# A change to a kernel

A Trainium2 kernel in Tile. Each change is traced through the code before it is run; then its result is given, and at the end why.

## The inputs

From the reference program:

~~~python
D_MODEL = 1024
BATCH = 1
SEQ = 1024
DEPTH = 1
CHUNK = 64
N_META = 16
N_HEADS = 8
HEAD_DIM = 64
V_HEAD_DIM = 2 * HEAD_DIM
ATT_QK = N_HEADS * 2 * HEAD_DIM
ATT_V = N_HEADS * V_HEAD_DIM
CONV_CH = D_MODEL
CONV_K = 31
D_FF = 2816
FFN_CONV_K = 3
QB = 128
NEG_INF = -1e30
IN_COLS = 2 * ATT_QK + ATT_V + 2 * CONV_CH + 2 * D_MODEL
kernel_name = "hybrid_diffattn_conformer_conv_stream_block"
_drawn_inputs = setup_inputs
def setup_inputs(seed: int = 0) -> dict:
    key = jax.random.key(seed)
    ks = jax.random.split(key, 24)
    f32 = jnp.float32
    nrm = lambda k, shape, scale: (jax.random.normal(k, shape, f32) * scale)
    gain = lambda k, shape: 1.0 + 0.05 * jax.random.normal(k, shape, f32)
    L = DEPTH
    return {
        "x": nrm(ks[0], (BATCH, SEQ, D_MODEL), 1.0),
        "meta_tokens": nrm(ks[1], (N_META, D_MODEL), 0.5),
        "norm_mix_w": gain(ks[2], (L, D_MODEL)),
        "w_in": nrm(ks[3], (L, D_MODEL, IN_COLS), D_MODEL ** -0.5),
        "lambda_q1": nrm(ks[4], (L, HEAD_DIM), 0.1),
        "lambda_k1": nrm(ks[5], (L, HEAD_DIM), 0.1),
        "lambda_q2": nrm(ks[6], (L, HEAD_DIM), 0.1),
        "lambda_k2": nrm(ks[7], (L, HEAD_DIM), 0.1),
        "subln_w": gain(ks[8], (L, V_HEAD_DIM)),
        "conv_dw_w": nrm(ks[9], (L, CONV_K, CONV_CH), CONV_K ** -0.5),
        "conv_dw_b": nrm(ks[10], (L, CONV_CH), 0.02),
        "conv_ln_w": gain(ks[11], (L, CONV_CH)),
        "conv_ln_b": nrm(ks[12], (L, CONV_CH), 0.02),
        "w_conv_out": nrm(ks[13], (L, CONV_CH, D_MODEL), CONV_CH ** -0.5),
        "w_out": nrm(ks[14], (L, D_MODEL, D_MODEL), D_MODEL ** -0.5),
        "norm_ffn_w": gain(ks[15], (L, D_MODEL)),
        "w_up": nrm(ks[16], (L, D_MODEL, 2 * D_FF), D_MODEL ** -0.5),
        "ffn_dw_w": nrm(ks[17], (L, FFN_CONV_K, 2 * D_FF), FFN_CONV_K ** -0.5),
        "ffn_dw_b": nrm(ks[18], (L, 2 * D_FF), 0.02),
        "w_down": nrm(ks[19], (L, D_FF, D_MODEL), D_FF ** -0.5),
        "norm_final_w": gain(ks[20], (D_MODEL,)),
    }
def setup_inputs(seed=0):
    import zlib
    import numpy as np
    out = dict(_drawn_inputs(seed))
    spreads = {}
    factors = {'lambda_k1': 4.194,
     'lambda_q2': 4.465,
     'conv_dw_b': 4.839,
     'conv_ln_w': 2.966,
     'conv_ln_b': 8.0,
     'ffn_dw_b': 4.263,
     'subln_w': 3.628,
     'norm_ffn_w': 2.941}
    for name, (base, spread) in spreads.items():
        noise = np.random.default_rng([zlib.crc32(name.encode()), seed]).standard_normal(out[name].shape)
        drawn = base * np.exp(spread * noise) if base else spread * noise
        out[name] = __import__('jax').numpy.asarray(drawn.astype(out[name].dtype))
    for name, factor in factors.items():
        out[name] = (out[name] * factor).astype(out[name].dtype)
    return out
~~~

## The kernel

This version passes the check below. Parts that the changes do not touch are left out, as marked.

~~~python
from contextlib import ExitStack
from functools import partial
import concourse.bass as bass
import concourse.tile as tile
from concourse import mybir
from concourse._compat import with_exitstack
from concourse.masks import make_identity
F32 = mybir.dt.float32
F32R = mybir.dt.float32r
AF = mybir.ActivationFunctionType
ALU = mybir.AluOpType
AX = mybir.AxisListType
PSUM = bass.MemoryType.PSUM
DRAM = bass.MemoryType.DRAM
P = 128
D = 1024
KT = 8
WARM = 18
T = 1040
NM = 16
T0 = 14
TN = T - T0
S = 1024
H = 8
HD = 64
CK = 31
FT = 22
LAMBDA_INIT = 0.2
CH_ALL = [(0, 348), (348, 346), (694, 346)]
# ... lines 30 to 45 stand in the diff
DIRECT = 2
W_LATER = 300
GROUPS = [3, 4, 4]
AHEAD, BEFORE = 5, 3
@with_exitstack
def trunk_kernel(
    ctx: ExitStack,
    tc: tile.TileContext,
    x: bass.AP,
    xT: bass.AP,
    w_in: bass.AP,
# ... lines 57 to 66 left out
):
    nc = tc.nc
    cpool = ctx.enter_context(tc.tile_pool(name="cpool", bufs=1, reuse_waits="tile"))
    wpool = ctx.enter_context(tc.tile_pool(name="wpool", bufs=1, reuse_waits="tile"))
    dpool = ctx.enter_context(tc.tile_pool(name="dpool", bufs=1, space=DRAM))
    def const(shape, name, dt=F32):
        return cpool.tile(shape, dt, tag=name, name=name)
    u_d = [dpool.tile([P, T], F32, tag=f"u_d{i}", name=f"u_d{i}") for i in range(H)]
    b12_d = [dpool.tile([P, KT // 2, T // 2], F32, tag=f"b12_d{i}", name=f"b12_d{i}") for i in range(2)]
    st_d = dpool.tile([P, TN], F32, tag="st_d", name="st_d")
    conv_d = [dpool.tile([P, TN], F32, tag=f"conv_d{i}", name=f"conv_d{i}") for i in range(H)]
    sga_d = [dpool.tile([P, TN], F32, tag=f"sga_d{i}", name=f"sga_d{i}") for i in range(H)]
    h_d = [dpool.tile([P, S], F32, tag=f"h_d{i}", name=f"h_d{i}") for i in range(KT)]
    a_d = [dpool.tile([P, S], F32, tag=f"a_d{i}", name=f"a_d{i}") for i in range(FT)]
    matt_d = [dpool.tile([P, S], F32, tag=f"matt_d{i}", name=f"matt_d{i}") for i in range(H)]
    sgc_d = [dpool.tile([P, TN], F32, tag=f"sgc_d{i}", name=f"sgc_d{i}") for i in range(H)]
# ... lines 83 to 85 left out
    nc.scalar.copy(ones_r, ones)
    ident = const([P, P], "ident")
    make_identity(nc, ident)
# ... lines 89 to 94 left out
    def load_w(src, later):
        raw = wpool.tile([P, KT * P], F32, tag="wraw", name="wraw", bufs=2)
        nc.sync.dma_start(raw, src)
        hi = wpool.tile([P, KT, P], F32R, tag="whi", name="whi", bufs=3)
        lo = wpool.tile([P, KT, P], F32R, tag="wlo", name="wlo", bufs=3)
        rv = raw.rearrange("p (k c) -> p k c", k=KT)
        tc.cur_priority += later
        nc.scalar.copy(hi, rv)
        nc.vector.tensor_tensor(out=lo, in0=rv, in1=hi.bitcast(F32), op=ALU.subtract)
        tc.cur_priority -= later
        return hi, lo
    class Weights:
        def __init__(self, srcs):
            self.srcs, self.ready, self.later = list(srcs), [], W_LATER
# ... lines 109 to 114 stand in the diff
            w = self.ready.pop(0)
            while self.srcs and len(self.ready) < 2:
                self.ahead()
            return w
    def mm3(ps, lh, ll, rh, rl, start, stop, on=False):
        nc.tensor.matmul(ps, lh, rh, start=start, stop=False, skip_group_check=on)
        nc.tensor.matmul(ps, lh, rl, start=False, stop=False, skip_group_check=on)
        nc.tensor.matmul(ps, ll, rh, start=False, stop=stop, skip_group_check=on)
    def proj(ps, w, xh, xl, o, n):
        for _ in projg(ps, w, xh, xl, o, n):
            pass
    def projg(ps, w, xh, xl, o, n):
        for k in range(KT):
            lo = xl[k] if isinstance(xl, list) else xl[:, k, :]
            mm3(ps, w[0][:, k, :], w[1][:, k, :], xh[:, k, o:o + n], lo[:, o:o + n],
                k == 0, k == KT - 1)
            if k % 2 and k < KT - 1:
                yield
    def rstd(dst, src, eps, n):
        nc.scalar.activation(dst, src, AF.Ln, bias=eps, scale=1.0 / n)
        nc.scalar.activation(dst, dst, AF.Exp, scale=-0.5)
    pa = ctx.enter_context(ExitStack())
    xnp = pa.enter_context(tc.tile_pool(name="xnp", bufs=1, side="right", reuse_waits="tile"))
    p1 = ctx.enter_context(ExitStack())
    ps_1 = p1.enter_context(tc.tile_pool(name="ps_1", bufs=4, space=PSUM))
    xh = xnp.tile([P, KT, T], F32R, tag="xh", name="xh")
    xl = xnp.tile([P, KT, T], F32R, tag="xl", name="xl")
    KH, HT, NH = KT // 2, T // 2, T // 4
    def quarter(f, t):
        return [x[:, KH * f:KH * f + KH, HT * t:HT * t + HT] for x in (xh, xl)]
# ... lines 145 to 147 left out
    def split(hi, lo, src):
        nc.scalar.copy(hi, src)
        nc.vector.tensor_tensor(out=lo, in0=src, in1=hi.bitcast(F32), op=ALU.subtract)
    def move(dst, src):
        nc.sync.dma_start(dst.bitcast(F32), src.bitcast(F32))
    warm = two("warm")
    for _ in range(WARM):
        nc.tensor.matmul(warm[:, 0, 0:P], ones, ones, start=True, stop=True)
    gate_tiles = [(40 + i, sga_d[i]) for i in range(H)] + [(48 + i, sgc_d[i]) for i in range(H)]
    weights = Weights([w_in[t] for t, _ in gate_tiles[:FIRST]])
# ... lines 158 to 161 left out
    taps = xnp.tile([P, KT, CK], F32, tag="taps", name="taps")
    tab = xnp.tile([P, KT, CK // 2 + 1], F32, tag="tab", name="tab")
    qm = xnp.tile([P, H, NM], F32, tag="qm", name="qm")
    km = xnp.tile([P, H, NM], F32, tag="km", name="km")
    vm = xnp.tile([P, H, NM], F32, tag="vm", name="vm")
    def gate(bank, w, dst, at):
        for c, (o, n) in enumerate(CH_OUT):
            ps = bank("ps_g")
            yield from projg(ps[:, :n], w, xh, xl, o, n)
            tg = tanhs[:, (at + c) % 2, :n]
            nc.scalar.activation(tg, ps[:, :n], AF.Tanh, scale=0.5)
            nc.sync.dma_start(dst[:, o - T0:o - T0 + n], tg)
# ... lines 174 to 180 stand in the diff
            for gi, (o, n) in enumerate(((0, 384), (384, 384), (768, 272))):
                tiles = []
                for t in range(o, o + n, P):
                    r = min(P, T - t)
                    xt = toks.tile([P, D], F32, tag="xt", name="xt", bufs=9)
                    nc.sync.dma_start(xt[:r], x[t:t + r, :])
                    tiles.append((t, r, xt))
                if gi == 0:
                    for _ in range(2):
                        weights.ahead()
                for t, r, xt in tiles:
                    c = rt[:r, t // P:t // P + 1]
                    nc.scalar.activation(toks.tile([P, D], F32, tag="sq", name="sq", bufs=3)[:r], xt[:r], AF.Square, accum_out=c)
                    nc.gpsimd.tensor_scalar(c, c, 1.0 / D, 1e-6, op0=ALU.mult, op1=ALU.add)
                    nc.gpsimd.tensor_tensor(out=c, in0=c, in1=half[:r], op=ALU.pow)
                    nc.vector.tensor_scalar(xt[:r], xt[:r], c, None, op0=ALU.mult)
                for k in range(KT):
                    if k % 2 == 0:
                        ps = two("ps_x")
                    xn = ps[:, k % 2, :]
                    for t, r, xt in tiles:
                        nc.tensor.transpose(xn[:, t - o:t - o + r], xt[:r, P * k:P * k + P], ident[:r, :r])
                    xn = xn[:, :n]
                    nw = pv[:, k:k + 1]
# ... lines 205 to 211 stand in the diff
        for part, d in zip(b12, b12_d):
            move(d, part)
        for i, (_, dst) in enumerate(gate_tiles[:FIRST]):
            for _ in gate(lambda name: two(name)[:, 0, :], weights(), dst, i):
# ... lines 216 to 222 stand in the diff
                    split(t[0][:, k], t[1][:, k], x_)
                else:
                    t4.append(x_)
        for k, x_ in enumerate(t4):
            split(b12[0][:, k], b12[1][:, k], x_)
        t4 = b12
    norm_ffn, norm_fin, ln_w, ln_b, dw_b = (pv[:, 8 * i:8 * i + 8] for i in range(1, 6))
    nc.sync.dma_start(taps, dww)
    nc.vector.tensor_scalar(taps, taps, 0.5, None, op0=ALU.mult)
    nc.vector.tensor_tensor(out=tab[:, :, 0:CK // 2], in0=taps[:, :, 0:CK - 1:2], in1=taps[:, :, 1:CK:2], op=ALU.add)
    nc.vector.tensor_copy(tab[:, :, CK // 2:], taps[:, :, CK - 1:CK])
# ... lines 234 to 237 left out
    lam_in = wx.tile([P, 4, P], F32, tag="s3", name="lam_in")[:, :, 0:HD]
    nc.sync.dma_start(lam_in, lam4)
    lam_p = lam_in[:, 0:2, :]
    nc.vector.tensor_tensor(out=lam_p, in0=lam_p, in1=lam_in[:, 2:4, :], op=ALU.mult)
# ... lines 242 to 244 left out
    neglam = const([P, 1], "neglam")
    nc.vector.tensor_tensor(out=neglam, in0=lam_s[:, 1:2], in1=lam_s[:, 0:1], op=ALU.subtract)
    nc.vector.tensor_scalar(neglam, neglam, -LAMBDA_INIT, None, op0=ALU.add)
    subs = const([P, 1], "subs")
    nc.vector.tensor_scalar(subs, pv[:, 48:49], 0.5 * (1.0 - LAMBDA_INIT), None, op0=ALU.mult)
    Z = CK - 1 - T0
    def conv(i, pool):
        n, m = TN // 2, TN // 2 + CK // 2
        tc.cur_priority += LATER
        u = pool.tile([P, Z + T], F32, tag="u", name="u")
        nc.gpsimd.memset(u[:, 0:Z], 0.0)
# ... lines 256 to 263 stand in the diff
        nc.vector.tensor_tensor(out=d1, in0=pair[:, 0:m, 0], in1=od[:, 0:m], op=ALU.subtract)
        nc.vector.tensor_tensor(out=d2, in0=pair[:, 1:m, 0], in1=od[:, 0:m - 1], op=ALU.subtract)
        tc.cur_priority -= LATER
        yield
        def tap(out, src, k, w, add):
            nc.vector.scalar_tensor_tensor(out=out, in0=src[:, k:k + n], scalar=w, in1=add,
                                           op0=ALU.mult, op1=ALU.add)
        work = [(t, od, k, tab[:, i, k:k + 1], t) for k in range(1, CK // 2 + 1)]
        for k in range(CK // 2 + 1):
            work.append((acc[:, 0, :], d1, k, taps[:, i, 2 * k:2 * k + 1], t if k == 0 else acc[:, 0, :]))
            if k < CK // 2:
                work.append((acc[:, 1, :], d2, k, taps[:, i, 2 * k + 1:2 * k + 2], t))
        while work:
            tc.cur_priority += LATER
            tap(*work.pop(0))
            tc.cur_priority -= LATER
            yield
# ... lines 281 to 286 left out
    def convs(which, pool):
        for i in which:
            yield from conv(i, pool)
    op1 = p1.enter_context(tc.tile_pool(name="op1", bufs=1, reuse_waits="tile"))
    slots = [0]
    def sparts(src):
        slots[0] += 1
        pool, tag, bufs = (wx, "x", 1) if slots[0] % 4 == 0 else (wpool, "", 3)
        hi = pool.tile([P, KT, P], F32R, tag=f"w{tag}hi", name="whi", bufs=bufs)
        lo = pool.tile([P, KT, P], F32R, tag=f"w{tag}lo", name="wlo", bufs=bufs)
        split(hi, lo, src)
        return [[hi[:, f:f + KH], lo[:, f:f + KH]] for f in (0, KH)]
    def sums(ta, tb):
        tc.cur_priority += W_LATER
        raws = []
        for t in (ta, tb):
            raw = wpool.tile([P, KT * P], F32, tag="wraw", name="wraw", bufs=2)
            nc.sync.dma_start(raw, w_in[t])
            raws.append(raw.rearrange("p (k c) -> p k c", k=KT))
        r1, r2 = raws
        (a11, a12), (a21, a22) = ([r[:, f:f + KH] for f in (0, KH)] for r in raws)
        f = {}
        f["a11"], f["a12"] = sparts(r1)
        tc.cur_priority -= W_LATER
        yield f
        tc.cur_priority += W_LATER
        s3 = wx.tile([P, KH, P], F32, tag="s3", name="s3")
        nc.vector.tensor_tensor(out=s3, in0=a11, in1=a21, op=ALU.subtract)
        nc.vector.tensor_tensor(out=a21, in0=a21, in1=a22, op=ALU.add)
        nc.vector.tensor_tensor(out=a11, in0=a21, in1=a11, op=ALU.subtract)
# ... lines 317 to 344 left out
        ps = two("ps_1")
# ... lines 346 to 348 left out
        f, ps, c11 = state
# ... lines 350 to 366 left out
        f, ps, other, c11, c12, c22 = state
# ... lines 368 to 385 left out
    done = [0]
    def side():
        done[0] += 1
        if done[0] > 8:
            for _ in range(3):
                next(early, None)
    order = [16, 8, 0]
    for i in range(1, H):
        order += [gate_tiles[FIRST + i - 1][0], 16 + i, 8 + i, i]
    order += [t for t, _ in gate_tiles[FIRST + H - 1:]]
    weights = Weights([w_in[t] for t in order] + [w_co[i] for i in range(KT)] + 2 * [w_o[i] for i in range(KT)])
    nxt = sums(*jobs[0][:2])
    first = next(nxt)
    for _ in nxt:
        pass
    state = begun(first)
    for n, job in enumerate(jobs):
        nxt = sums(*jobs[n + 1][:2]) if n + 1 < len(jobs) else iter(())
        f = next(nxt, None)
        state = grown(state, nxt, side)
        ahead = begun(f) if f else None
        job[2](*ended(state, nxt, side))
        state = ahead
    for _ in range(2):
        weights.ahead()
    for _ in early:
        pass
    p1.close()
    for part, d in zip(b12, b12_d):
        move(part, d)
    pm = ctx.enter_context(ExitStack())
    ps_m = pm.enter_context(tc.tile_pool(name="ps_m", bufs=2, space=PSUM))
    pt_a = ctx.enter_context(ExitStack())
    sp = pt_a.enter_context(tc.tile_pool(name="sp", bufs=1, reuse_waits="tile"))
    ps_s = pt_a.enter_context(tc.tile_pool(name="ps_s", bufs=2, space=PSUM))
    ps_t = pt_a.enter_context(tc.tile_pool(name="ps_t", bufs=1, space=PSUM))
    def bank(name, parts=P):
        return ps_m.tile([P, 512], F32, tag="bank", name=name)
    def tbank(name, tag="pt"):
        return ps_t.tile([P, 512], F32, tag=tag, name=name)
    R = [slice(0, HD), slice(HD, P)]
    def pair(name):
        return [sp.tile([P, T], F32R, tag=f"{name}{m}", name=f"{name}{m}", bufs=1) for m in range(2)]
    def key(kh, kl, w, o, n):
        ps = bank("ps_k")
        yield from projg(ps[:, :n], w, xh, xl, o, n)
        nc.scalar.copy(kh[0][:, o:o + n], ps[:, :n])
        nc.vector.tensor_tensor(out=kl[0][:, o:o + n], in0=ps[:, :n],
                                in1=kh[0][:, o:o + n].bitcast(F32), op=ALU.subtract)
        yield
    def key_twice(i, kh, kl):
        nc.gpsimd.tensor_tensor(out=km[:, i, :], in0=kh[0][:, 0:NM].bitcast(F32),
                                in1=kl[0][:, 0:NM].bitcast(F32), op=ALU.add)
        for k in (kh, kl):
# ... lines 440 to 483 stand in the diff
        nc.tensor.matmul(ps, qs, kh[m][:, k0:k0 + n], start=True, stop=False)
        nc.tensor.matmul(ps, qs, kl[m][:, k0:k0 + n], start=False, stop=True)
    M3 = [slice(32 * i, 32 * i + NM) for i in range(3)]
    def stack(dst, his, src):
        lo = ({0, 1, 2} - set(his)).pop()
        for i in his:
# ... lines 490 to 498 stand in the diff
                    t = 4 * b + c
                    nc.tensor.transpose(ps[:, c * P:(c + 1) * P], vt[:, NM + t * P:NM + (t + 1) * P], ident)
                src = ps.rearrange("p (c e) -> p c e", c=4)
                hi, lo = vh[:, 4 * b:4 * b + 4, :], vl[:, 4 * b:4 * b + 4, :]
            else:
                nc.tensor.transpose(ps[:NM, 0:P], vt[:, 0:NM], ident)
                stack(v3, (0, 1), ps[:NM, 0:P])
# ... lines 506 to 514 stand in the diff
            qk = (kh, kl, qq)
            mx = ap.tile([P, 4], F32, tag="mx", name="mx", bufs=3)
# ... lines 517 to 524 stand in the diff
                for m in range(2):
                    scores(ps[:, m, :max(L, 256)], m, q, 0, max(L, 256), *qk)
                nc.vector.memset(ps[0:HD, :, L - HD:L], NEG)
                nc.vector.tensor_reduce(out=mx[:, 0:2], in_=ps[:, :, :L], axis=AX.X, op=ALU.max, negate=True)
                for m in range(2):
                    nc.scalar.activation(p[m][:, :L], ps[:, m, :L], AF.Exp, bias=mx[:, m:m + 1],
                                         accum_out=sm[:, m:m + 1])
            else:
                for m in range(2):
                    n = L // 2 if L <= 1024 else 392
                    ps = ps_s.tile([P, 2, 512], F32, tag="s", name="ps_s")
                    for c in range(2):
                        scores(ps[:, c, :n], m, q, c * n, n, *qk)
                    if L <= 1024:
                        nc.vector.memset(ps[0:HD, 1, n - HD:n], NEG)
                        nc.vector.tensor_reduce(out=mx[:, m:m + 1], in_=ps[:, :, :n], axis=AX.XY,
                                                op=ALU.max, negate=True)
                    else:
                        r = L - 2 * n
                        p2 = tbank("ps_s2")
                        scores(p2[:, :r], m, q, 2 * n, r, *qk)
                        nc.vector.memset(p2[0:HD, r - HD:r], NEG)
# ... lines 547 to 553 left out
                    if L > 1024:
                        nc.scalar.activation(p[m][:, 2 * n:L], p2[:, :r], AF.Exp, bias=mx[:, m:m + 1],
                                             accum_out=sm[:, 2 + m:3 + m])
                if L > 1024:
# ... lines 558 to 560 left out
            nc.vector.tensor_tensor(out=rc[:, 1:2], in0=rc[:, 1:2], in1=neglam, op=ALU.mult)
            nc.scalar.activation(p[0][:, :L], p[0][:, :L], AF.Copy, scale=rc[:, 0:1])
            nc.vector.scalar_tensor_tensor(out=p[0][:, :L], in0=p[1][:, :L], scalar=rc[:, 1:2],
                                           in1=p[0][:, :L], op0=ALU.mult, op1=ALU.add)
            prob[j] = p[0]
        def turned(g, b):
            a = prob[2 * g], prob[2 * g + 1]
            pt = tbank("pt")
            if b < 0:
                for c in range(2):
                    nc.tensor.transpose(pt[:NM, c * P:(c + 1) * P], a[c][:, 0:NM], ident)
                stack(a3, (0, 2), pt[:NM, :2 * P])
                return
            else:
                for kk in range(2):
                    kt = 2 * b + kk
                    for c in range(2):
                        dst = pt[:, (2 * kk + c) * P:(2 * kk + c + 1) * P]
                        if kt <= 2 * g + c:
                            nc.tensor.transpose(dst, a[c][:, NM + kt * P:NM + (kt + 1) * P], ident)
                        else:
                            nc.scalar.activation(dst, ident, AF.Copy, scale=0.0)
                src = pt
                hi = ap.tile([P, 512], F32R, tag="ah", name="ah", bufs=2)
                lo = ap.tile([P, 512], F32R, tag="al", name="al", bufs=2)
            nc.scalar.copy(hi, src)
            nc.vector.tensor_tensor(out=lo, in0=src, in1=hi.bitcast(F32), op=ALU.subtract)
            part[g, b] = hi, lo
        def weighted(g, b):
            if b < 0:
                out[g] = tbank("po", "po")
# ... lines 592 to 619 stand in the diff
                nc.tensor.matmul(ps[:, c, :], ones_r, sqh[:, sl], start=True, stop=False)
                nc.tensor.matmul(ps[:, c, :], ones_r, sql[:, sl], start=False, stop=True)
# ... lines 622 to 647 stand in the diff
            if i % 2 == 0:
                two = ps_s.tile([P, 2, 512], F32, tag="s", name=name)
            ps = two[:, i % 2, :n]
            nc.tensor.matmul(ps, ones, st[:, o:o + n], start=True, stop=True)
# ... lines 652 to 658 stand in the diff
        nc.sync.dma_start(st, st_d)
        yield
        mean = sp.tile([P, 2, TN // 2], F32, tag="acc", name="mean", bufs=1).rearrange("p c n -> p (c n)")
        lnsums(st, "mean", lambda ps, o, n: nc.scalar.activation(mean[:, o:o + n], ps, AF.Copy, scale=1.0 / D))
        yield
        st = sp.tile([P, Z + T], F32, tag="u", name="st2", bufs=1)[:, :TN]
        for k in range(KT):
            c = row(k)
            nc.vector.tensor_tensor(out=c, in0=c, in1=mean, op=ALU.subtract)
            nc.sync.dma_start(conv_d[k], c)
            nc.scalar.activation(c if k else st, c, AF.Square)
            if k:
# ... lines 671 to 676 stand in the diff
        for m in range(2):
            for h in range(H):
                r = slice(HD * m, HD * m + HD)
# ... lines 680 to 686 stand in the diff
        nc.scalar.activation(e2, e2, AF.Exp)
        nc.vector.tensor_reduce(out=m2, in_=e2, axis=AX.X, op=ALU.add)
        nc.vector.reciprocal(m2, m2)
        nc.vector.tensor_tensor(out=e2, in0=e2, in1=m2.to_broadcast(full), op=ALU.mult)
        a2 = const([2, H, NM], "a2")
        nc.vector.scalar_tensor_tensor(out=a2, in0=e2[:, 1], scalar=neglam[0:2], in1=e2[:, 0],
                                       op0=ALU.mult, op1=ALU.add)
        yield
        ps = tbank("ps_mt")
        for h in range(H):
# ... lines 697 to 703 stand in the diff
            for c in range(4):
                nc.tensor.transpose(ps[:NM, c * P:(c + 1) * P], vm[:, 4 * b + c, :], ident)
            nc.vector.tensor_copy(vmt[:, 4 * b:4 * b + 4, :], ps[:NM].rearrange("p (h e) -> p h e", e=P))
        yield
        ps = tbank("ps_mo")
        for h in range(H):
            nc.tensor.matmul(ps[:, 2 * h:2 * h + 2], vmt[:, h, :], a2t[:, h, :], start=True, stop=True)
        oq = const([P, 2 * H], "oq")
        nc.scalar.activation(oq, ps[:, 0:2 * H], AF.Square)
        nc.scalar.activation(om, ps[:, 0:2 * H], AF.Copy, scale=subs)
        yield
        ps = tbank("ps_mr")
# ... lines 716 to 735 stand in the diff
    def wbank(name):
        turn[0] += 1
        if turn[0] % 4 == 0:
            return bank(name)
        return ps_b.tile([P, 512], F32, tag="bank", name=name)
    rp = ctx.enter_context(ExitStack())
    lp = rp.enter_context(tc.tile_pool(name="lp", bufs=1, reuse_waits="tile"))
    def row(name, dt=F32):
        return lp.tile([P, TN], dt, tag="row", name=name, bufs=12)
    ch = lp.tile([P, KT, TN], F32R, tag="ch", name="ch")
    cl = []
    def layernorm():
        for k in range(KT):
            c = row("c")
            nc.sync.dma_start(c, conv_d[k])
            nc.vector.tensor_tensor(out=c, in0=c, in1=rln, op=ALU.mult)
            y = row("y")
            nc.scalar.activation(y.rearrange("p (n two) -> p two n", two=2), c.rearrange("p (two n) -> p two n", two=2),
                                 AF.Silu, bias=ln_b[:, k:k + 1], scale=ln_w[:, k:k + 1])
            cl.append(row("cl", F32R))
            split(ch[:, k, :], cl[k], y)
            yield
    together(layernorm(), gates)
    for _ in gates:
        pass
    pa.close()
    pb = ctx.enter_context(ExitStack())
    bp = pb.enter_context(tc.tile_pool(name="bp", bufs=1, side="right", reuse_waits="tile"))
    mh = bp.tile([P, KT, 2 + TN], F32R, tag="mh", name="mmh")
    ml = bp.tile([P, KT, 2 + TN], F32R, tag="ml", name="mml")
    for m in (mh, ml):
        nc.scalar.activation(m[:, :, 0:2], ones[:, 0:2 * KT].rearrange("p (k c) -> p k c", c=2), AF.Copy, scale=0.0)
    mp = rp.enter_context(tc.tile_pool(name="mp", bufs=1, reuse_waits="tile"))
    for i in range(KT):
        if i == KT - 1:
            weights.later = 0
        w = weights()
        for o, n in CH:
            s = slice(o, o + n)
# ... lines 775 to 784 left out
            nc.vector.scalar_tensor_tensor(out=ma, in0=ga, scalar=1.0, in1=ma, op0=ALU.add, op1=ALU.mult)
# ... lines 786 to 798 left out
    op0 = ctx.enter_context(tc.tile_pool(name="op0", bufs=1, reuse_waits="tile"))
    x1 = ctx.enter_context(ExitStack())
    xp1 = x1.enter_context(tc.tile_pool(name="xp1", bufs=1, reuse_waits="tile"))
    hx = ctx.enter_context(ExitStack())
    op = hx.enter_context(tc.tile_pool(name="op", bufs=1, reuse_waits="tile"))
# ... lines 804 to 828 left out
        ps = banks("fss")
# ... lines 830 to 837 left out
    for _ in out_proj(0):
        pass
    b11, b21 = block(xp1, "b11"), block(xp1, "b21")
    for i, _ in enumerate(out_proj(1)):
# ... lines 842 to 844 left out
    fp = ctx.enter_context(tc.tile_pool(name="fp", bufs=1, side="right", reuse_waits="tile"))
    x2 = ctx.enter_context(ExitStack())
    xp2 = x2.enter_context(tc.tile_pool(name="xp2", bufs=1, side="right", reuse_waits="tile"))
# ... lines 848 to 875 left out
    while todo:
        grp, todo = todo[:3], todo[3:]
        ws = [halves(load_w(w_up[ct], 0)) for ct in grp]
# ... lines 879 to 891 left out
        (x11, x12), (x21, x22) = ([t[:, k] for t in b] for b in h1)
# ... lines 893 to 897 left out
    wp = ex.enter_context(tc.tile_pool(name="wp", bufs=1, reuse_waits="tile"))
    def parts(src, odd):
        n = src.shape[1]
        pool, tag, bufs = (wp, "x", 2) if odd else (wpool, "", 3)
        hi = pool.tile([P, KT, P], F32R, tag=f"w{tag}hi", name="whi", bufs=bufs)[:, :n]
# ... lines 903 to 905 left out
    def seven(p):
# ... lines 907 to 911 left out
            raw = pool.tile([P, KT * P], F32, tag=tag, name="wraw", bufs=2)
# ... lines 913 to 917 left out
        (s1, s2), (s3, s4) = ((s[:, 0:KH], s[:, KH:]) for s in (sa, sb))
        a11, a12, a21, a22 = a1[:, 0:KH], a1[:, KH:], a2[:, 0:KH], a2[:, KH:]
# ... lines 920 to 930 left out
        (a11, a12, a22), (s1, s2, s3, s4) = ws
# ... lines 932 to 940 left out
        ps = product(banks("ps_u"), (s1, t1))
# ... lines 942 to 952 left out
    ws = seven(DIRECT)
    for p in range(DIRECT, FT):
# ... lines 955 to 961 left out
        ws = nxt
# ... lines 963 to 965 left out
    rps = [ctx.enter_context(tc.tile_pool(name=f"rp{i}", bufs=1, reuse_waits="tile")) for i in range(2)]
    dp = ctx.enter_context(tc.tile_pool(name="dp", bufs=1, reuse_waits="tile"))
    lnp = ctx.enter_context(tc.tile_pool(name="lnp", bufs=1, side="right", reuse_waits="tile"))
# ... lines 969 to 997 left out
            hi, lo = (wpool.tile([P, S], F32R, tag=tag, name="part", bufs=3).rearrange("p (t n) -> p t n", t=2)
                      for tag in ("whi", "wlo"))
        else:
            hi, lo = (dp.tile([P, 2, 512], F32R, tag=tag, name="part", bufs=3) for tag in ("shi", "slo"))
# ... lines 1002 to 1014 left out
    ready = []
# ... lines 1016 to 1027 left out
    def add(i, units, s=slice(0, 512)):
        for u, ps in enumerate(units):
# ... lines 1030 to 1035 left out
    def summed(js):
        units = [banks("ps_d") for _ in range(2)]
        for j in js:
            prepare()
            wh, wl, xh, xl = ready.pop(0)
# ... lines 1041 to 1074 left out
        nc.scalar.activation(lnw, after, AF.Ln, bias=ones[:, 0:1], scale=0.0)
# ... lines 1076 to 1079 left out
    for _ in range(BEFORE):
# ... lines 1081 to 1085 left out
    for _ in range(AHEAD - BEFORE):
        prepare()
    for g, js in enumerate(pairs[:last]):
        for prod in ORDER:
            units = summed(js)
# ... lines 1091 to 1108 left out
    units = summed(js)
    for u, ps in enumerate(units):
# ... lines 1111 to 1116 left out
    units = summed(js)
    add(6, units)
    add(7, units)
    parts = []
    for _ in js:
# ... lines 1122 to 1127 left out
        ps = banks("ps_d").rearrange("p t (b n) -> p (t b) n", b=2)
# ... lines 1129 to 1138 left out
def kernel(x, meta_tokens, norm_mix_w, w_in, lambda_q1, lambda_k1, lambda_q2, lambda_k2,
# ... lines 1140 to 1171 left out
    arrays, args = {}, []
    for name, a in ins.items():
        arrays[f"in_{name}_dram"] = a
        args.append(nc.dram_tensor(f"in_{name}_dram", a.shape, mybir.dt.from_np(a.dtype), kind="ExternalInput").ap())
    args.append(nc.dram_tensor("out_dram", (P, KT, S), F32, kind="ExternalOutput").ap())
# ... lines 1177 to 1181 left out
~~~

## The check

Each version is built for the chip and then run in the instruction-level simulator with its race detector on. The run must end, and the outputs must be finite and agree with the reference within bounds. A version can fail by a data race, a semaphore race, a deadlock, NaN or inf, wrong values, a read of memory that it has not written, or a refusal by the build. The simulator fills memory that was never written with NaN and refuses most reads of bytes that still belong to an earlier tile. Tile gives a tile its slot at its first write; tiles of one tag take their slots in the order in which the code first writes them, while other ready work may be reordered; a deadlock over slots is found when the kernel is built.

## Change 1, to the kernel above

~~~diff
--- before.py
+++ after.py
@@ -30,16 +30,17 @@
 CH_OUT = [(14, 342), (356, 342), (698, 342)]
 NEG = -1e30
 UNITS = [
-    "s0 v0 n", "s1", "", "", "v1", "s2", "", "", "s3 v2 t0m", "", "t00", "", "a0m", "a00 s4", "t1m t10 s5",
-    "a1m", "t11", "a10", "t2m t20", "a11", "a2m s6", "t21 a20", "t22 a21", "s7", "", "a22", "", "", "", "",
-    "", "", "t3m", "t30", "", "", "t31 a3m", "", "a30", "", "t32 a31", "", "a32", "", "t33", "", "a33", "",
+    "", "", "", "", "", "s0", "s1", "v0", "", "s2", "v1", "", "v2 t0m", "s3", "t00", "a0m", "s4", "a00",
+    "t1m", "s5", "t10 a1m", "", "t11 a10", "s6", "a11", "s7", "t2m", "", "t20 a2m", "", "t21 a20", "",
+    "t22 a21", "", "a22", "", "t3m", "", "t30 a3m", "", "t31 a30", "", "t32 a31", "", "t33 a32", "", "a33",
+    "", "", "", "n",
 ]
 UNITS_8 = [
-    "v0 n s0 s1", "", "", "s2 v1", "", "v2", "t0m a0m", "", "s3 s4 t00 a00", "", "", "t1m s5 t10 s6", "",
-    "t11 a1m a10 t2m t21", "", "a11 t20", "", "a2m a20 a21", "t22 s7 a22", "t31", "t30 t3m", "", "a3m", "a30",
-    "a31", "t32", "a32", "t33 a33", "",
+    "s0 s1", "v0", "", "s2", "v1", "", "v2 t0m", "s3", "t00", "a0m", "s4 a00", "t1m", "s5", "t10 a1m", "", "t11 a10",
+    "s6", "a11", "s7", "t2m", "", "t20 a2m", "", "t21 a20", "", "t22 a21", "", "a22", "", "t3m", "", "t30 a3m", "",
+    "t31 a30", "", "t32 a31", "", "t33 a32", "", "a33", "", "n",
 ]
-STATS_FROM, METAS_FROM = 8, 18
+METAS_FROM = 8
 FIRST = 4
 EARLY = 2
 LATER = 1000
@@ -109,6 +110,10 @@
         def ahead(self):
             if self.srcs:
                 self.ready.append(load_w(self.srcs.pop(0), self.later))
+        def take(self):
+            if not self.ready:
+                self.ahead()
+            return self.ready.pop(0)
         def __call__(self):
             if not self.ready:
                 self.ahead()
@@ -174,7 +179,6 @@
             yield
     wx = p1.enter_context(tc.tile_pool(name="wx", bufs=1, reuse_waits="tile"))
     with tc.tile_pool(name="xp", bufs=1, reuse_waits="tile") as xp:
-        xf = xp.tile([P, KT, T], F32, tag="xf", name="xf")
         rt = xp.tile([P, 9], F32, tag="rt", name="rt")
         with tc.tile_pool(name="toks", bufs=1, side="right", reuse_waits="tile") as toks:
             nc.sync.dma_start(pv, pvec)
@@ -205,7 +209,6 @@
                     nc.scalar.activation(xh[:, k, o:o + n], xn, AF.Copy, scale=nw)
                     nc.vector.scalar_tensor_tensor(out=xl[:, k, o:o + n], in0=xn, scalar=nw,
                                                    in1=xh[:, k, o:o + n].bitcast(F32), op0=ALU.mult, op1=ALU.subtract)
-                    nc.scalar.activation(xf[:, k, o:o + n], xn, AF.Copy, scale=nw)
         tp = p1.enter_context(tc.tile_pool(name="tp", bufs=1, side="right", reuse_waits="tile"))
         t1, t2, t3 = ([tp.tile([P, KH, HT], F32R, tag=f"t{i}{part}", name=f"t{i}{part}") for part in "hl"]
                       for i in range(1, 4))
@@ -216,7 +219,11 @@
                 pass
         t4 = []
         for k in range(KH):
-            (x11, x12), (x21, x22) = ([xf[:, k + f, HT * t:HT * t + HT] for t in range(2)] for f in (0, KH))
+            xf = [xp.tile([P, T], F32, tag=f"xf{f}", name="xf", bufs=4 if f else 2) for f in range(2)]
+            for f, x_ in enumerate(xf):
+                nc.vector.tensor_tensor(out=x_, in0=xh[:, k + KH * f].bitcast(F32), in1=xl[:, k + KH * f].bitcast(F32),
+                                        op=ALU.add)
+            (x11, x12), (x21, x22) = ([x_[:, HT * t:HT * t + HT] for t in range(2)] for x_ in xf)
             for x_, a, b, t in ((x11, x12, x11, t1), (x12, x22, x12, t3), (x22, x22, x11, t2), (x21, x21, x22, None)):
                 nc.vector.tensor_tensor(out=x_, in0=a, in1=b, op=ALU.subtract)
                 if t:
@@ -256,8 +263,8 @@
         nc.sync.dma_start(u[:, Z:], u_d[i])
         pair = u.rearrange("p (n two) -> p n two", two=2)
         od = pair[:, :, 1]
-        d1 = pool.tile([P, m], F32, tag="d1", name="d1", bufs=1)
-        d2 = pool.tile([P, m - 1], F32, tag="d2", name="d2", bufs=1)
+        d = pool.tile([P, 2 * m], F32, tag="d", name="d", bufs=1)
+        d1, d2 = d[:, 0:m], d[:, m:2 * m - 1]
         acc = pool.tile([P, 2, n], F32, tag="acc", name="acc", bufs=1)
         t = acc[:, 1, :]
         nc.scalar.activation(t, od[:, 0:n], AF.Identity, bias=dw_b[:, i:i + 1], scale=tab[:, i, 0:1])
@@ -440,44 +447,59 @@
             for r in R[::-1]:
                 move(k[1][r, :], k[0][R[1], :])
             move(k[0][R[1], :], k[0][R[0], :])
-    def query(i, q, w):
+    def query(i, q, w, o, n):
         sc = HD ** -0.5
-        for o, n in CH_OUT:
-            ps = bank("ps_q")
-            yield from projg(ps[:, :n], w, xh, xl, o, n)
-            if o == T0:
-                nc.scalar.activation(qm[:, i, T0:NM], ps[:, 0:2], AF.Copy, scale=sc)
-            nc.scalar.activation(q[0][:, o:o + n], ps[:, :n], AF.Copy, scale=sc)
-            nc.vector.scalar_tensor_tensor(
-                out=q[1][:, o:o + n], in0=ps[:, :n], scalar=sc, in1=q[0][:, o:o + n].bitcast(F32),
-                op0=ALU.mult, op1=ALU.subtract)
-            yield
-        s = slice(T0, T)
-        t = sp.tile([P, T], F32R, tag="qt", name="qt", bufs=1)[0:HD]
-        move(t[:, s], q[0][R[1], s])
-        move(q[0][R[1], s], q[1][R[0], s])
-        move(q[1][R[0], s], t[:, s])
-    def value(i, vt, w):
-        for o, n in CH_ALL:
-            ps = bank("ps_v")
-            yield from projg(ps[:, :n], w, xh, xl, o, n)
-            nc.scalar.copy(vt[:, o:o + n], ps[:, :n])
-            yield
-        nc.gpsimd.tensor_copy(vm[:, i, :], vt[:, 0:NM])
+        ps = bank("ps_q")
+        yield from projg(ps[:, :n], w, xh, xl, o, n)
+        s = slice(o, o + n)
+        if o == T0:
+            nc.scalar.activation(qm[:, i, T0:NM], ps[:, 0:2], AF.Copy, scale=sc)
+        nc.scalar.activation(q[0][:, s], ps[:, :n], AF.Copy, scale=sc)
+        nc.scalar.activation(q[1][R[1], s], ps[R[1], :n], AF.Copy, scale=sc)
+        low = sp.tile([P, 342], F32R, tag="qt", name="qt", bufs=2)[:, :n]
+        nc.vector.scalar_tensor_tensor(
+            out=low, in0=ps[:, :n], scalar=sc, in1=q[0][:, s].bitcast(F32),
+            op0=ALU.mult, op1=ALU.subtract)
+        move(q[0][R[1], s], low[R[0]])
+        move(q[1][R[0], s], low[R[1]])
+        yield
+    def value(vt, w, o, n):
+        ps = bank("ps_v")
+        yield from projg(ps[:, :n], w, xh, xl, o, n)
+        nc.scalar.copy(vt[:, o:o + n], ps[:, :n])
+        yield
     heads = {}
     def inputs(i):
+        parts = [lambda: (partial(value, sp.tile([P, T], F32, tag="vt", name="vt", bufs=1)), CH_ALL),
+                 lambda: (partial(key, pair("kh"), pair("kl")), CH_ALL),
+                 lambda: (partial(query, i, pair("q")), CH_OUT)]
+        done = []
+        def end(n):
+            f = done[n][0].args
+            if n == 0:
+                nc.gpsimd.tensor_copy(vm[:, i, :], f[0][:, 0:NM])
+            if n == 1:
+                key_twice(i, *f)
         if i:
             n = FIRST + i - 1
             yield from gate(bank, weights(), gate_tiles[n][1], n)
-        vt = sp.tile([P, T], F32, tag="vt", name="vt", bufs=1)
-        yield from value(i, vt, weights())
-        wk = weights()
-        kh, kl = pair("kh"), pair("kl")
-        for o, n in CH_ALL:
-            yield from key(kh, kl, wk, o, n)
-        key_twice(i, kh, kl)
-        q = pair("q")
-        yield from query(i, q, weights())
+            for n, part in enumerate(parts):
+                done.append(part())
+                w = weights()
+                for c in done[n][1]:
+                    yield from done[n][0](w, *c)
+                end(n)
+        else:
+            done = [part() for part in parts]
+            ws = [weights.take() for _ in parts]
+            for c in range(3):
+                for n, w in enumerate(ws):
+                    yield from done[n][0](w, *done[n][1][c])
+                    if c == 2:
+                        end(n)
+            for _ in range(2):
+                weights.ahead()
+        vt, (kh, kl), q = done[0][0].args[0], done[1][0].args, done[2][0].args[1]
         heads[i] = vt, kh, kl, q
     def scores(ps, m, q0, k0, n, kh, kl, q):
         qs = q[m][:, q0:q0 + P]
@@ -490,9 +512,13 @@
             nc.scalar.copy(dst[M3[i], :], src)
         nc.vector.tensor_tensor(out=dst[M3[lo], :], in0=src, in1=dst[M3[0], :].bitcast(F32), op=ALU.subtract)
     def attention(h, vt, kh, kl, qq, units=UNITS):
-        vh = sp.tile([P, H, P], F32R, tag="vh", name="vh", bufs=1)
-        vl = sp.tile([P, H, P], F32R, tag="vl", name="vl", bufs=1)
+        late = {}
+        def mine(tag, shape, dt):
+            if tag not in late:
+                late[tag] = sp.tile(shape, dt, tag=tag, name=tag, bufs=1)
+            return late[tag]
         def tokens(b):
+            vh, vl = (mine(t, [P, H, P], F32R) for t in ("vh", "vl"))
             ps = tbank("ps_vt")
             if b < 2:
                 for c in range(4):
@@ -506,9 +532,6 @@
                 return
             nc.scalar.copy(hi, src)
             nc.vector.tensor_tensor(out=lo, in0=src, in1=hi.bitcast(F32), op=ALU.subtract)
-        os = sp.tile([P, S], F32, tag="os", name="os", bufs=1)
-        sqh = sp.tile([P, S], F32R, tag="sqh", name="sqh", bufs=1)
-        sql = sp.tile([P, S], F32R, tag="sql", name="sql", bufs=1)
         prob, meta, part, out = {}, {}, {}, {}
         def probs(j):
             q, L = NM + P * j, NM + P * (j + 1)
@@ -517,8 +540,10 @@
             sm = ap.tile([P, 4], F32, tag="sm", name="sm", bufs=3)
             if L <= 528:
                 p = [ap.tile([P, 528], F32, tag="p0s", name="p0s", bufs=3)]
+            elif L <= 784:
+                p = [ap.tile([P, 784], F32, tag="p0m", name="p0m", bufs=2)]
             else:
-                p = [ap.tile([P, T], F32, tag="p0l", name="p0l", bufs=3)]
+                p = [ap.tile([P, T], F32, tag="p0l", name="p0l", bufs=2)]
             p.append(ap.tile([P, T], F32, tag="p1", name="p1", bufs=1))
             if L <= 512:
                 ps = ps_s.tile([P, 2, 512], F32, tag="s", name="ps_s")
@@ -592,28 +617,22 @@
                 nc.tensor.matmul(out[g][:, :2 * P], v3, a3, start=True, stop=False)
                 return
             hi, lo = part[g, b]
+            vh, vl = late["vh"], late["vl"]
             for kk in range(2):
                 kt = 2 * b + kk
                 sl = slice(2 * P * kk, 2 * P * kk + 2 * P)
                 mm3(out[g][:, :2 * P], vh[:, kt, :], vl[:, kt, :], hi[:, sl], lo[:, sl],
                     False, kt == 2 * g + 1)
             if b == g:
+                os, sqh, sql = mine("os", [P, S], F32), mine("sqh", [P, S], F32R), mine("sql", [P, S], F32R)
                 sl = slice(2 * P * g, 2 * P * g + 2 * P)
                 o, sq = out[g][:, :2 * P], out[g][:, 2 * P:]
                 nc.scalar.activation(sqh[:, sl], o, AF.Square)
                 nc.scalar.activation(sq, o, AF.Square)
                 nc.scalar.activation(os[:, sl], o, AF.Copy, scale=subs)
                 nc.vector.tensor_tensor(out=sql[:, sl], in0=sq, in1=sqh[:, sl].bitcast(F32), op=ALU.subtract)
-        for unit in units:
-            for what in unit.split():
-                n = [-1 if x == "m" else int(x) for x in what[1:]]
-                {"v": tokens, "s": probs, "t": turned, "a": weighted, "n": norm}[what[0]](*n)
-            yield
-        ending.append((h, os, sqh, sql))
-    ending = []
-    def norm():
-        if ending:
-            h, os, sqh, sql = ending.pop()
+        def norm():
+            os, sqh, sql = (late[t] for t in ("os", "sqh", "sql"))
             ps = ps_s.tile([P, 2, 512], F32, tag="s", name="ps_ss")
             for c in range(2):
                 sl = slice(512 * c, 512 * c + 512)
@@ -622,26 +641,19 @@
             rstd(ps, ps, eps6, P)
             nc.vector.tensor_tensor(out=os, in0=os, in1=ps.rearrange("p c n -> p (c n)"), op=ALU.mult)
             nc.sync.dma_start(matt_d[h], os)
+        for unit in units:
+            for what in unit.split():
+                n = [-1 if x == "m" else int(x) for x in what[1:]]
+                {"v": tokens, "s": probs, "t": turned, "a": weighted, "n": norm}[what[0]](*n)
+            yield
     def together(main, *sides):
         for _ in main:
             for side in sides:
                 next(side, None)
-    late = convs(range(EARLY, H), sp)
-    together(inputs(0), late)
-    ap = pt_a.enter_context(tc.tile_pool(name="ap", bufs=1, reuse_waits="tile"))
-    v3 = ap.tile([64 + NM, P], F32R, tag="v3", name="v3", bufs=1)
-    a3 = ap.tile([64 + NM, 2 * P], F32R, tag="a3", name="a3", bufs=1)
-    for t in (v3, a3):
-        nc.scalar.activation(t[:, 0:P], ident[0:64 + NM, :], AF.Copy, scale=0.0)
-    nc.scalar.activation(a3[:, P:], ident[0:64 + NM, :], AF.Copy, scale=0.0)
-    for i in range(1, H):
-        scores_of = attention(i - 1, *heads[i - 1])
-        together(inputs(i), scores_of, late)
-        for _ in scores_of:
-            pass
-    for _ in late:
-        pass
-    gates = (x for n, (_, d) in enumerate(gate_tiles[FIRST + H - 1:]) for x in gate(bank, weights(), d, n))
+    CH = [(o - T0, n) for o, n in CH_OUT]
+    def aside():
+        yield from convs(range(EARLY, H), sp)
+        yield from lnstats()
     rln = xnp.tile([P, TN], F32, tag="rln", name="rln")
     def lnsums(st, name, func):
         for i, (o, n) in enumerate(CH):
@@ -652,7 +664,7 @@
             func(ps, o, n)
     def lnstats():
         def row(k):
-            c = sp.tile([P, T], F32, tag=("qt", "vt")[k % 2], name="lnc", bufs=1)[:, :TN]
+            c = sp.tile([P, TN + CK - 1], F32, tag="d", name="lnc", bufs=1)[:, :TN]
             nc.sync.dma_start(c, conv_d[k])
             return c
         st = sp.tile([P, Z + T], F32, tag="u", name="st", bufs=1)[:, :TN]
@@ -671,6 +683,22 @@
                 nc.vector.tensor_tensor(out=st, in0=st, in1=c, op=ALU.add)
             yield
         lnsums(st, "var", lambda ps, o, n: rstd(rln[:, o:o + n], ps, eps5, D))
+    late = aside()
+    together(inputs(0), late)
+    ap = pt_a.enter_context(tc.tile_pool(name="ap", bufs=1, reuse_waits="tile"))
+    v3 = ap.tile([64 + NM, P], F32R, tag="v3", name="v3", bufs=1)
+    a3 = ap.tile([64 + NM, 2 * P], F32R, tag="a3", name="a3", bufs=1)
+    for t in (v3, a3):
+        nc.scalar.activation(t[:, 0:P], ident[0:64 + NM, :], AF.Copy, scale=0.0)
+    nc.scalar.activation(a3[:, P:], ident[0:64 + NM, :], AF.Copy, scale=0.0)
+    before = iter(())
+    for i in range(1, H):
+        this = attention(i - 1, *heads[i - 1])
+        together(inputs(i), before, this, late)
+        before = this
+    for _ in late:
+        pass
+    gates = (x for n, (_, d) in enumerate(gate_tiles[FIRST + H - 1:]) for x in gate(bank, weights(), d, n))
     om = const([P, 2 * H], "om")
     def metas():
         ps = ps_s.tile([P, 2, 512], F32, tag="s", name="ps_ms")
@@ -680,7 +708,7 @@
                 nc.tensor.matmul(ps[0:2, m, h * NM:(h + 1) * NM], qm[r, h, T0:NM], km[r, h, :], start=True, stop=True)
         s2 = ps[0:2, :, 0:H * NM].rearrange("p m (h k) -> p m h k", k=NM)
         m2 = const([2, 2, H, 1], "m2")
-        e2 = ap.tile([2, 2, H, NM], F32, tag="p0s", name="e2", bufs=3)
+        e2 = sp.tile([P, TN + CK - 1], F32, tag="d", name="e2", bufs=1)[0:2, 0:2 * H * NM].rearrange("p (m h k) -> p m h k", m=2, h=H)
         full = [2, 2, H, NM]
         nc.vector.tensor_reduce(out=m2, in_=s2, axis=AX.X, op=ALU.max)
         nc.vector.tensor_tensor(out=e2, in0=s2, in1=m2.to_broadcast(full), op=ALU.subtract)
@@ -697,7 +725,7 @@
             nc.tensor.transpose(ps[:NM, 2 * h:2 * h + 2], a2[:, h, :], ident[0:2, 0:2])
         a2t = const([NM, H, 2], "a2t")
         nc.vector.tensor_copy(a2t, ps[:NM, 0:2 * H].rearrange("p (h c) -> p h c", c=2))
-        vmt = ap.tile([NM, H, P], F32, tag="p1", name="vmt", bufs=1)
+        vmt = sp.tile([P, Z + T], F32, tag="u", name="vmt", bufs=1)[:NM, 0:H * P].rearrange("p (h e) -> p h e", h=H)
         for b in range(2):
             yield
             ps = tbank("ps_mv")
@@ -716,20 +744,15 @@
         nc.tensor.matmul(ps[:, 0:2 * H], ones, oq, start=True, stop=True)
         rstd(oq, ps[:, 0:2 * H], eps6, P)
         nc.vector.tensor_tensor(out=om, in0=om, in1=oq, op=ALU.mult)
-    CH = [(o - T0, n) for o, n in CH_OUT]
-    stats, meta = lnstats(), metas()
+    meta = metas()
     for j, _ in enumerate(attention(H - 1, *heads[H - 1], UNITS_8)):
         for _ in range(1 + j % 2):
             next(gates, None)
-        if j >= STATS_FROM:
-            next(stats, None)
-        if j >= METAS_FROM:
+        next(before, None)
+        if j >= METAS_FROM and j % 3 == 0:
             next(meta, None)
-    for side in (stats, meta):
-        for _ in side:
-            next(gates, None)
-    norm()
-    next(gates, None)
+    for _ in meta:
+        next(gates, None)
     pt_a.close()
     ps_b = pm.enter_context(tc.tile_pool(name="ps_b", bufs=6, space=PSUM))
     turn = [0]
~~~

### Trace

**Step 1. Hunks in order.**
- `UNITS`/`UNITS_8` are reordered, `n` moves to the end, and `METAS_FROM = 8`.
- `Weights.take` pops with no refill.
- `xf` leaves the whole-tile form. It becomes tags `xf0` (2 slots) and `xf1` (4 slots), rebuilt from `xh + xl`.
- Conv `d1`, `d2` become slices of one tag `d`.
- `query` works by chunk with `low` (tag `qt`, 2 slots). `value` works by chunk.
- `inputs(0)` interleaves three weights.
- `attention` creates `vh`, `vl`, `os`, `sqh`, `sql` late and owns `norm`. New tag `p0m` (2 slots), and `p0l` goes from 3 to 2.
- `lnstats` joins the `late` stream, with rows in `d`.
- Attention runs across two heads' inputs as `before`/`this`.
- `metas` puts `e2` in `d` and `vmt` in `u`.

**Step 2. xf.** Are the bytes right and alive? For k=0 the adds read `xh[:, 0]`, `xh[:, 4]` and the matching `xl`. At k=3 they read 3 and 7. The overwrite `split(b12[0][:, k], ...)` comes in a later loop, after all eight reads. `t4` keeps the `x21` slices of four `xf1` tiles, and there are 4 slots. `xf0` is spent within its trip, so 2 suffice. Space is 6×4160 = 24960 against 33280. Both operands are SBUF on the same partitions. hi+lo restores x up to lo's rounding.

**Step 3. Conv tag `d`.** n = 513 and m = 528. `d` is 1056 wide, d1 is 0:528 and d2 is 528:1055. The row `TN + CK - 1` is 1026+30 = 1056, the same size.

**Step 4. Query layout.** Before, q[0] = [hi0; lo0] and q[1] = [hi1; lo1]. Now `q[0][:, s]` gets hi, `q[1][R[1], s]` gets hi1, and `low` is taken from q[0] before `move(q[0][R[1], s], low[R[0]])` overwrites hi1 there. The result is q[0] = [hi0; lo0], q[1] = [lo1; hi1]. Does the swap change the score? `key_twice` moves the same key rows to both halves of `k[1]`, so the sum over 128 rows is unchanged. Columns 0..13 of q stay unwritten, and `scores` reads from column 16. The activation on rows 64..127 has matching starts, which is legal.

**Step 5. inputs(0) and weights.** Order is 16, 8, 0. Two were loaded by the earlier `ahead()` calls. The third `take` loads the last, filling three `whi` slots. All 27 products-by-k loops are issued before the two closing `ahead()` calls, so those wait only on earlier work. Then `inputs(1)` pops gate, 17, 9, 1, as `order` lists. `done[1][0].args` is (kh, kl), and `done[2][0].args[1]` is q. The names resolve.

**Step 6. Single-slot head tiles against interleaving.** `projg` yields at k=1,3,5, and each chunk yields once more: 4 per chunk, 12 per part, 48 per `inputs(i)`, assuming the gate ends with the printed `yield`. Unit index j runs after yield j+1.
- vt is rewritten after yield 15. The last old read, `v2`, is index 12, after yield 13.
- kh is rewritten after yield 27. `s7` is index 25, after yield 26.
- q is rewritten after yield 39, later still.

All old reads precede the new first writes in code, so no slot waits on a later reader.

**Step 7. Two attentions alive.** `UNITS` counts 18+14+15+4 = 51. In the first 48 calls indices 0..47 run, through `a33` at 46. Indices 48..50 run in the next head's first three trips, with `n` at trip 3. The new head's first allocations are `s0` at index 5, `v0` at 7 (vh), `v2 t0m` at 12 and `os` at `a00`, 17. All come after `n`. For the last head, `before` finishes `n` at j=2, while `UNITS_8` has `a00` at 10 and `v0` at 1, after `a33` of the previous head. `late["os"]` exists before `norm` reads it.

**Step 8. Probability slots.** p0s has 3 slots for s0..s3. `s3` (13) comes before `t00` (14), which still reads prob[0]. Is that a cycle? The `s3` Exp waits for the slot. `t00` needs only `pt`, prob[0], prob[1] and ah/al, none held by s3: L=528 uses no `p2`, and of the PSUM tiles s3 holds `ps_s` ones only. `t00` is ready and may go first, so the wait ends. s4, s5 (L 656, 784) fit `p0m`, and s6, s7 (912, 1040) `p0l`, one slot each.

**Step 9. ah/al with 2 slots.** t30, then `t31 a30`, then `t32 a31`: t32 takes t30's slot, whose reader a30 was coded two units earlier. `t33 a32` takes t31's after a31. Group 1 holds t10, t11 at once, and that fits. a3: `t1m` (18) follows `a0m` (15), `t2m` (26) follows `a1m` (20), `t3m` (36) follows `a2m` (28). `po` is opened by each `a?m` after the previous group's end.

**Step 10. lnstats in the stream.** `aside` finishes the convs before lnstats, so the st_d load follows all convs. `st2` in `u` is first written after the mean sums read `st`. The row in `d` has one slot, and each row's use is coded before the next load. Does a low-priority conv behind the ordered `s` tiles make a cycle? Later score tiles may wait for the lnsums tile, which waits on convs, but printed conv taps need only `u`, `d`, `acc` and constants. No return edge appears. Lines 281 to 286 are left out. `late` is drained before `metas`, whose `e2` (256 columns) and `vmt` (1024 of 1056) therefore follow lnstats' last use.

**Step 11. Space.** Per partition, padded to 32 bytes:
- sp: vt and pairs 29120, qt 2752, vh/vl 8192, os/sqh/sql 12288, u 4224, d 4224, acc 4128 = 64928.
- ap: v3/a3 1536, small about 288, p0s 6336, p0m 6272, p0l 8320, p1 4160, ah/al 8192 = about 35104.
- wpool: 32768.
- xnp: 73728, plus tanhs at about 2736 if it is there.

The sum is about 209264, and visible constants add about 2700: near 212000 of about 212,800 (the Trainium skill's SBUF page gives about 208 KiB usable). The change adds 704 bytes (p0 +2112, qt −1408). It fits on the printed lines, but tanhs' pool and some constants are left out, so the margin is thin and not proven.

**Step 12. PSUM.** ps_m 2, ps_s 4, ps_t 2 make 8 banks, unchanged. Metas' `tbank` uses are each emptied before the next yield in the printed lines.

**Step 13. Weighing.** No race, unwritten read or slot cycle was found. The riskiest access is the overwrite of single-slot kh while the previous head's scores run, closed by `s7` standing at index 25 of `UNITS`. What remains is the thin SBUF margin, then an unseen conv tail. The forecast is that the version will pass.

Verdict before the run: it passes the check (chance of passing: 80 in 100).

### Result

The version passed the check. It also gave the right result on a Trainium2 chip.

## Why change 1 passed

A near version deadlocked:

~~~text
DeadlockException: Deadlock detected!
Tile p1_9378 (needed by I-9394, InstActivation from kernel.py::577) is waiting for a slot of tag 'p1' (without tag= or offset=, a tile's tag is its name) of pool 'ap' (bufs=1); all of that tag's slots are held by vmt_9307.
Tile ps_mv_9481 (needed by I-9482, InstMatmult from kernel.py::733) is waiting for a slot of tag 'pt' of pool 'ps_t' (bufs=1); all of that tag's slots are held by ps_s2_9458.
Tile ps_ss_9861 (needed by I-9862, InstMatmult from kernel.py::639) is waiting for a slot of tag 's' of pool 'ps_s' (bufs=2); all of that tag's slots are held by ps_s_9387, ps_s_9453.
[cut]
~~~

From that version to this one:

~~~diff
--- before.py
+++ after.py
@@ -709,5 +709,5 @@
         s2 = ps[0:2, :, 0:H * NM].rearrange("p m (h k) -> p m h k", k=NM)
         m2 = const([2, 2, H, 1], "m2")
-        e2 = ap.tile([2, 2, H, NM], F32, tag="p0s", name="e2", bufs=3)
+        e2 = sp.tile([P, TN + CK - 1], F32, tag="d", name="e2", bufs=1)[0:2, 0:2 * H * NM].rearrange("p (m h k) -> p m h k", m=2, h=H)
         full = [2, 2, H, NM]
         nc.vector.tensor_reduce(out=m2, in_=s2, axis=AX.X, op=ALU.max)
@@ -726,5 +726,5 @@
         a2t = const([NM, H, 2], "a2t")
         nc.vector.tensor_copy(a2t, ps[:NM, 0:2 * H].rearrange("p (h c) -> p h c", c=2))
-        vmt = ap.tile([NM, H, P], F32, tag="p1", name="vmt", bufs=1)
+        vmt = sp.tile([P, Z + T], F32, tag="u", name="vmt", bufs=1)[:NM, 0:H * P].rearrange("p (h e) -> p h e", h=H)
         for b in range(2):
             yield
~~~

The easiest place to break was `metas` running inside the last head's attention. It steps at j = 9, 12, 15, 18, 21 and 24 (`if j >= METAS_FROM and j % 3 == 0`). `vmt` is first written at j = 15. Its second half, through `ps_mv`, comes at 18 and its last reader, `ps_mo`, at 21. `UNITS_8` puts `s6` at index 16 and `s7` at 18, inside that life.

The near version kept `vmt` in tag `p1`, one slot. Its message says `p1_9378` waits for `vmt_9307`, while `ps_mv_9481` waits for the `pt` slot held by `ps_s2_9458`. By the id order, `p1_9378` is likely `s6`'s and `ps_s2_9458` is `s7`'s, since only L > 1024 takes `tbank("ps_s2")`. So `vmt` could not be finished until `s7` freed `pt`, and `s6` stood behind `vmt`. The message, which is cut, does not name the link that keeps `s7` from freeing `pt`, but the printed lines give one: the Exp that reads `p2` writes `p[m]`, and for m = 1 that is `s7`'s own `p1` tile, which stands behind `s6`'s.

Here `vmt` lies in tag `u` of `sp`. The printed attention code uses no `u`, and `for _ in late:` drains the convs and `lnstats`, its other users, first. `probs` no longer waits for `vmt` over `p1`. That a one-slot tag blocks while another tile holds its slot comes from the message.

The trace in hindsight. The forecast was right, but for only part of the reason. Step 10 held part of the reason, that `late` is drained before `metas`, yet used it only against `lnstats`; the j = 15 to 21 life of `vmt` was never set against `s6` and `s7`, and step 8 did not treat `p1`. Step 13 named `kh` as the riskiest access instead.

Step 5's count is false: "All 27 products-by-k loops". Three weights by three chunks make 9 `projg` calls, one k loop each.

Steps 10 (the conv tail) and 11 (where `tanhs` lies) rested on left-out lines; the gate's last `yield`, which step 6 assumed, is printed in the diff. The pass settles the SBUF space doubt of step 11 and shows that the build found no slot cycle through the conv tail of step 10.

To carry over. When a side generator is interleaved with a main one and borrows a single-slot tag, list the main generator's first writes of that tag between the borrowed tile's first write and last read, and check whether the borrower needs a slot that those writers hold.
